# A change to a kernel

A Trainium2 kernel in raw Bass. Each change is traced through the code before it is run; then its result is given, and at the end why.

## The inputs

From the reference program:

~~~python
D_MODEL = 1024
BATCH = 1
SEQ = 512
DEPTH = 1
PLE_DIM = 256
SSD_WIDTH = D_MODEL // 2
ATT_WIDTH = D_MODEL - SSD_WIDTH
MIX_WIDTH = SSD_WIDTH + ATT_WIDTH
SSD_HEAD_DIM = 64
SSD_HEADS = SSD_WIDTH // SSD_HEAD_DIM
SSD_GROUPS = 2
SSD_STATE = 128
SSD_CONV = 4
SSD_CHUNK = 128
SSD_CONV_CH = SSD_WIDTH + 2 * SSD_GROUPS * SSD_STATE
SSD_NORM_EPS = 1e-5
ATT_HEAD_DIM = 64
ATT_HEADS = ATT_WIDTH // (2 * ATT_HEAD_DIM)
Q_BLOCK = 128
SUBLN_EPS = 1e-5
OFF_Z = 0
OFF_XBC = OFF_Z + SSD_WIDTH
OFF_DT = OFF_XBC + SSD_CONV_CH
OFF_Q = OFF_DT + SSD_HEADS
OFF_K = OFF_Q + ATT_WIDTH
OFF_V = OFF_K + ATT_WIDTH
IN_PROJ = OFF_V + ATT_WIDTH
N_EXPERTS = 32
TOP_K = 4
D_EXPERT = D_MODEL
SWIGLU_LIMIT = 7.0
SWIGLU_ALPHA = 1.702
EXPERT_BLOCK = 128
NORM_EPS = 1e-6
kernel_name = 'hybrid_ssd_diffattn_moe_ple'
~~~

The reference program's inputs, by name, type and shape:

~~~text
x: float32 [1, 512, 1024]
p: float32 [1, 1, 512, 256]
g_mix: float32 [1, 1024]
w_in: float32 [1, 1024, 3080]
conv_w: float32 [1, 4, 1024]
conv_b: float32 [1, 1024]
dt_bias: float32 [1, 8]
a_log: float32 [1, 8]
d_skip: float32 [1, 8]
ssd_norm_w: float32 [1, 512]
lam_q1: float32 [1, 64]
lam_k1: float32 [1, 64]
lam_q2: float32 [1, 64]
lam_k2: float32 [1, 64]
subln_w: float32 [1, 128]
w_out: float32 [1, 1024, 1024]
g_ffn: float32 [1, 1024]
w_router: float32 [1, 1024, 32]
b_router: float32 [1, 32]
w_up: float32 [1, 32, 1024, 2048]
b_up: float32 [1, 32, 2048]
w_down: float32 [1, 32, 1024, 1024]
b_down: float32 [1, 32, 1024]
g_ple: float32 [1, 1024]
w_ple_gate: float32 [1, 1024, 1024]
w_ple_proj: float32 [1, 256, 1024]
g_final: float32 [1024]
~~~

## The kernel

This version passes the check below. Parts that the changes do not touch are left out, as marked.

~~~python
import math
from contextlib import ExitStack
import concourse.bass as bass
from concourse import mybir
F32 = mybir.dt.float32
F32R = mybir.dt.float32r
I32 = mybir.dt.int32
U32 = mybir.dt.uint32
ALU = mybir.AluOpType
ACT = mybir.ActivationFunctionType
AX = mybir.AxisListType.X
P = 128
BANK = 512
# ... lines 14 to 21 left out
N_PARAMS = 8
# ... lines 23 to 25 left out
def hybrid_ssd_diffattn_moe_ple_kernel(
    nc, x, p, g_mix, w_in, conv_w, conv_b, dt_bias, a_log, d_skip, ssd_norm_w,
    lam_q1, lam_k1, lam_q2, lam_k2, subln_w, w_out, g_ffn, w_router, b_router,
    w_up, b_up, w_down, b_down, g_ple, w_ple_gate, w_ple_proj, g_final, out,
):
    T, D = x.shape[1], x.shape[2]
    NT = T // P
    KD = D // P
    PLE = p.shape[3]
    SSD_W = ssd_norm_w.shape[1]
    NH = dt_bias.shape[1]
    HP = SSD_W // NH
    NG = 2
    HG = NH // NG
# ... lines 40 to 42 left out
    CT = CH // P
    XT = SSD_W // P
    ATT_W = D - SSD_W
    AH = 4
    DH = lam_q1.shape[1]
    VH = 2 * DH
    E = w_router.shape[2]
    TOPK = 4
    OFF_Z, OFF_XBC = 0, SSD_W
    OFF_DT = OFF_XBC + CH
    OFF_Q = OFF_DT + NH
    OFF_K = OFF_Q + ATT_W
    OFF_V = OFF_K + ATT_W
    B = P
    EXTRA = T * TOPK // B
# ... lines 58 to 61 left out
    UP_CHUNKS, DOWN_CHUNKS = KD, KD // 2
# ... lines 63 to 65 left out
    SPLITS = UP_SPLIT + DOWN_SPLIT
    PARTS = 3
    assert len(SPLITS) % PARTS == 0 and len(DOWN_SPLIT) == PARTS
# ... lines 69 to 74 stand in the diff
    hn_rows = nc.dram_tensor("hn_rows", (T, D), F32).ap()
    y_rows = nc.dram_tensor("y_rows", (T * TOPK, D), F32).ap()
    x_v = x.rearrange("b (j p) d -> p (b j) d", p=P)
# ... lines 78 to 80 left out
    w_in_v = w_in.rearrange("o (k p) n -> p (o k) n", p=P)
# ... lines 82 to 85 left out
    with ctx:
        place = {}
        def sb(name, shape, dt=F32):
            place[name] = -(-nc.sbuf_base // 32) * 32
            return ctx.enter_context(nc.sbuf_tensor(name, shape, dt))
        def sem(name):
            return ctx.enter_context(nc.semaphore(name))
        ring = sb("ring", [P, SLOTS, SLOT])
        xres = sb("xres", [P, NT, D])
        hT = sb("hT", [P, KD, T])
        xbcT = sb("xbcT", [P, CT, T])
        qkT = sb("qkT", [P, 2 * AH, T])
        zs = sb("zs", [P, NT, SSD_W])
        vt = sb("vt", [P, NT, ATT_W])
        work = sb("work", [P, 4608])
        ident = sb("ident", [P, P])
        upper = sb("upper", [P, P])
        strict = sb("strict", [P, P])
        ones = sb("ones", [P, P])
        attmask = sb("attmask", [P, P])
# ... lines 106 to 112 stand in the diff
        alog = sb("alog", [P, NH])
        dskip = sb("dskip", [P, NH])
        normw = sb("normw", [P, SSD_W])
# ... lines 116 to 121 stand in the diff
        ssq = sb("ssq", [P, 20])
        rstd = sb("rstd", [P, 20])
        dts = sb("dts", [P, 12, NT * NH])
# ... lines 125 to 137 left out
        def over(name, host, at, cols):
            return nc.alloc_sbuf_tensor_at(name, [P, cols], F32R, offset=place[host] + 4 * at)
        w_hi = [over(f"w_hi{b}", "ring", (RING + 2 * b) * SLOT, SLOT) for b in range(PARTS)]
# ... lines 141 to 146 stand in the diff
        bias_tab = over("bias_tab", "hT", 0, 3 * D)
        up_hot = sb("up_hot", [2 * E, B], F32R)
        down_hot = sb("down_hot", [2 * E, B], F32R)
        def carve(buf, at, shape):
            n = 1
            for s in shape:
                n *= s
            v = buf[:, at:at + n]
            if len(shape) == 2:
                v = v.rearrange("p (a b) -> p a b", a=shape[0])
            if len(shape) == 3:
# ... lines 158 to 163 stand in the diff
        b_tok = carve(work, 3 * SSD_W, [NG * NS])
        cb_mask = carve(work, 3 * SSD_W + 256, [NG, P])
        seg = carve(work, 4 * SSD_W, [NH, P])
        prevT = carve(work, 6 * SSD_W, [SSD_W])
        yrow = carve(work, 7 * SSD_W, [SSD_W])
        ysq = carve(work, 8 * SSD_W, [SSD_W])
        probs = carve(work, 0, [2, 2, T])
        wgt = carve(work, 4 * T, [2, T])
        wgtT = carve(work, 6 * T, [2, T])
        logits = carve(work, 2048, [NT, E])
        top8 = carve(work, 2176, [NT, 8])
        topi_u = carve(work, 2208, [NT * 8]).bitcast(U32).rearrange("p (a b) -> p a b", a=NT)
        topi = carve(work, 2240, [NT, 8])
        chosen = carve(work, 2272, [NT, E])
        rankv = carve(work, 2400, [NT, E])
        onehot = carve(work, 2528, [NT, E])
        small = carve(work, 2656, [64])
        counts = carve(work, 2720, [E])
        extra = carve(work, 2752, [E])
        cum = carve(work, 2784, [E])
        blk_e = carve(work, 2816, [EXTRA])
        blk_b = carve(work, 2848, [EXTRA])
        sel = carve(work, 2880, [EXTRA, E])
        sel2 = carve(work, 2880 + EXTRA * E, [EXTRA, E])
# ... lines 188 to 190 left out
        gate_s, up_s, sig_s = [carve(qk_flat, q * D, [D]) for q in range(3)]
        bias_rows = qk_flat[:, D:4 * D]
        x_whole = carve(vt_flat, 0, [len(UP_WHOLE), B])
        a_whole = carve(vt_flat, 2 * B, [2 * len(DOWN_WHOLE), B])
        gfin = vt_flat[:, D:2 * D]
        wrt = carve(zs_flat, 0, [KD, E])
        gffn = zs_flat[:, KD * E:KD * E + D]
        xg = zs_flat[:, 0:D]
        yg = zs_flat[:, D:2 * D]
        slot_hot = carve(work, 0, [NT, B])
        hT_flat = hT[:, :, :].rearrange("p a b -> p (a b)")
        xbc_flat = xbcT[:, :, :].rearrange("p a b -> p (a b)")
        p_rows = carve(vt_flat, 0, [NT, PLE])
        pT = carve(hT_flat, 3 * D, [2, T])
        w_proj_s = carve(work, 2 * D, [2, D])
        pw = carve(hT_flat, 0, [NT, D])
        gple = vt_flat[:, 0:D]
        sig_t = carve(qk_flat, D, [2, D])
        squares = carve(qk_flat, 0, [D])
        lam_prod = carve(work, 4 * D, [2, DH])
        lamv = carve(work, 4 * D + 2 * DH, [4, DH])
        iota_i = work[:, 4 * D + 6 * DH:4 * D + 6 * DH + P].bitcast(I32)
        osq = xbcT[:, 0, :]
        orow = xbcT[:, NT:2 * NT, :]
        out_row = carve(zs_flat, 0, [2, D])
        def dense(slot):
            return ring[:, slot, :].rearrange("p (k n) -> p k n", k=KD)
        ps = ctx.enter_context(nc.psum_tensor("ps", [P, 8, BANK], F32))
        x_loaded = [sem(f"x_loaded{j}") for j in range(NT)]
        gain_loaded = sem("gain_loaded")
        params_loaded = sem("params_loaded")
# ... lines 222 to 226 left out
        slot_loaded = [sem(f"slot_loaded{s}") for s in range(SLOTS)]
        up_loaded = [sem(f"up_loaded{k}") for k in range(UP_CHUNKS)]
        down_loaded = [sem(f"down_loaded{c}") for c in range(DOWN_CHUNKS)]
        consts_ready = sem("consts_ready")
        squared = sem("squared")
# ... lines 232 to 237 stand in the diff
        bias_ready = sem("bias_ready")
        projected = sem("projected")
# ... lines 240 to 336 left out
        N_PROJ_CH = CT
        G_Z = CT
# ... lines 339 to 344 stand in the diff
            if k in UP_WHOLE:
                eng.wait_ge(up_used, i * UP_CHUNKS + k + 1)
# ... lines 347 to 357 left out
        def _(sp):
            for j in range(NT):
                sp.dma_start(xres[:, j, :], x_v[:, j, :]).then_inc(x_loaded[j], 16)
            sp.wait_ge(gain_loaded, 16)
# ... lines 362 to 372 stand in the diff
                             ).then_inc(up_loaded[k], 16)
            def load_down(e, c):
                rows = slice(c * 2 * P, (c + 1) * 2 * P)
                src = (w_down[0, e, rows, :] if isinstance(e, int)
# ... lines 377 to 388 stand in the diff
            sp.dma_start(gffn, g_ffn.to_broadcast([P, D])).then_inc(gffn_loaded, 16)
            sp.wait_ge(attended, UNITS)
            for q in range(2):
                rows = slice(q * E, (q + 1) * E)
                sp.dma_start(bias_rows[rows, 0:2 * D], b_up[0]).then_inc(bias_rows_loaded, 16)
                sp.dma_start(bias_rows[rows, 2 * D:3 * D], b_down[0]).then_inc(bias_rows_loaded, 16)
            sp.dma_start(p_rows, p.rearrange("o b (j p) c -> p (o b j) c", p=P)).then_inc(p_loaded, 16)
            sp.dma_start(gfin, g_final.rearrange("(a n) -> a n", a=1).to_broadcast([P, D])).then_inc(tail_loaded, 16)
            for j in range(NT):
                sp.wait_ge(normed, NT + j + 1)
                sp.dma_start(hn_v[:, j, :], hrow[:, j % 2, :]).then_inc(hn_stored[j], 16)
            def load_block(i, e, before):
                for k in range(UP_CHUNKS):
                    if k >= RING:
                        wait_up_free(sp, i, k - RING)
                    elif k + RING < UP_CHUNKS:
                        wait_up_free(sp, i - 1, k + RING)
                    elif is_static(i, 2):
# ... lines 407 to 429 left out
            for c in range(4):
# ... lines 431 to 434 left out
                sp.dma_start(ring[:, c, :].rearrange("p (f n) -> p f n", f=2),
                             w_gate_v[:, 2 * c:2 * c + 2, :]).then_inc(slot_loaded[c], 16)
            sp.wait_ge(down_used, (n - 1) * DOWN_CHUNKS + 1)
            sp.dma_start(gple, g_ple.to_broadcast([P, D])).then_inc(gple_loaded, 16)
            sp.wait_ge(scattered, n * 16)
            for j in range(NT):
# ... lines 441 to 443 left out
                sp.dma_start(ring[:, s:s + 2, :].rearrange("p a n -> p (a n)"), y_v[j]).then_inc(y_loaded[j % Y_BUFS], 16)
# ... lines 445 to 450 left out
        def _(pool):
# ... lines 452 to 476 left out
            pool.reg_mov(last_token, T - 1)
            last_row = pool.alloc_register("last_row")
            pool.reg_mov(last_row, T * TOPK - 1)
# ... lines 480 to 511 left out
        def _(act):
# ... lines 513 to 515 left out
                steps += 1
                ins.then_inc(act_step, 1)
                act.wait_ge(act_step, steps)
# ... lines 519 to 525 stand in the diff
                    act.dma_start(convw_t[:, k, :], conv_w[0, k].rearrange("(t p) -> p t", p=P)).then_inc(params_loaded, 16)
                act.dma_start(dtb[:], row(dt_bias)).then_inc(params_loaded, 16)
                act.dma_start(alog[:], row(a_log)).then_inc(params_loaded, 16)
            def load_late_params():
                with nc.allow_non_contiguous_dma(reason="small parameters by partition"):
                    for dst, src in ((dskip[:], d_skip), (normw[:], ssd_norm_w),
                                     (lamv[:, 0, :], lam_q1), (lamv[:, 1, :], lam_k1), (lamv[:, 2, :], lam_q2),
                                     (lamv[:, 3, :], lam_k2), (subln[:], subln_w), (brt[:], b_router)):
                        act.dma_start(dst, row(src)).then_inc(late_params_loaded, 16)
            def square_of_tile(col, j):
                if col >= 1:
                    act.wait_ge(squared, col)
                nc.scalar.activation(squares, xres[:, j, :], ACT.Square,
                                     accum_out=ssq[:, col:col + 1]).then_inc(squared, 1)
# ... lines 540 to 555 stand in the diff
            nc.scalar.activation(dts[:, 4, :], dts[:, 3, :], ACT.Ln).then_inc(dt_l, 1)
            act.wait_ge(lam_dots, 1)
            nc.scalar.activation(lam_s[:, 2:4], lam_s[:, 0:2], ACT.Exp).then_inc(lam_exps, 1)
            def copy_group(g):
                act.wait_ge(projected, g + 1)
                bank = ps[:, g % 2, :]
                if g < G_QK:
                    ins = nc.scalar.activation(zs[:, g - G_Z, :], bank, ACT.Silu)
                elif g < G_QK + AH:
                    ins = nc.scalar.activation(qkT[:, g - G_QK, :], bank, ACT.Copy, scale=float(DH) ** -0.5)
                elif g < G_V:
                    ins = nc.scalar.activation(qkT[:, g - G_QK, :], bank, ACT.Copy)
                else:
                    ins = nc.scalar.activation(vt[:, g - G_V, :], bank, ACT.Copy)
# ... lines 570 to 575 stand in the diff
            for c in range(NT):
                act.wait_ge(seg_ready, c + 1)
                nc.scalar.activation(seg, seg, ACT.Exp).then_inc(seg_exp, 1)
# ... lines 579 to 584 stand in the diff
                    act.wait_ge(y_root, c)
                for q in range(NG):
                    ins = nc.scalar.activation(ysq[:, q * half:(q + 1) * half], yrow[:, q * half:(q + 1) * half],
                                               ACT.Square, accum_out=ssq[:, 16 + q:17 + q])
                    ins.then_inc(y_squared, 1)
                act.wait_ge(y_mean, c + 1)
# ... lines 591 to 596 stand in the diff
                                     ACT.Copy).then_inc(mix_copied, 1)
            def exp_unit(u):
                nk = (u // AH + 1) * P
# ... lines 600 to 607 left out
            def copy_w(u):
# ... lines 609 to 612 left out
                nc.scalar.activation(wgtT[:, u % 2, 0:nk], ps[:, 4 + u % 2, 0:nk], ACT.Copy).then_inc(w_copied, 1)
# ... lines 614 to 620 left out
            def copy_o(b):
                act.wait_ge(mix_turned, NT + b + 1)
                nc.scalar.activation(hT[:, XT:KD, b * P:(b + 1) * P], ps[:, 6 + b % 2, :].rearrange("p (k t) -> p k t", k=AH),
                                     ACT.Copy).then_inc(mix_copied, 1)
# ... lines 625 to 640 left out
            def split_hi(i, q, after_loop=False):
# ... lines 642 to 648 left out
                elif is_static(i, 1):
# ... lines 650 to 655 left out
                if is_up:
                    act.wait_ge(up_loaded[chunk], 16 * (i + 1))
                    nc.scalar.activation(w_hi[b][:], ring[:, chunk % RING, :], ACT.Copy).then_inc(up_hi, 1)
                else:
                    act.wait_ge(down_loaded[chunk], 16 * i)
                    nc.scalar.activation(w_hi[b][:], ring[:, 2 + chunk, :], ACT.Copy).then_inc(down_hi, 1)
# ... lines 662 to 664 left out
            def copy_y(i):
# ... lines 666 to 668 left out
                nc.scalar.activation(yg.rearrange("p (a n) -> p a n", a=2), ps[:, 4:6, :], ACT.Copy).then_inc(y_ready, 1)
            turned = ps[:, 6:8, :].rearrange("p a (k n) -> p (a k) n", n=B)
            def copy_x(i):
                act.wait_ge(x_turned, i + 1)
                nc.scalar.activation(x_whole, turned[:, UP_WHOLE[0]:KD:UP_WHOLE[1] - UP_WHOLE[0], :], ACT.Copy).then_inc(xT_hi_ready, 1)
                nc.scalar.activation(xT_hi, turned, ACT.Copy).then_inc(xT_hi_ready, 1)
            def copy_a(i):
                act.wait_ge(a_turned, i + 1)
                nc.scalar.activation(a_whole, turned[:, 0:2 * len(DOWN_WHOLE), :], ACT.Copy).then_inc(aT_hi_ready, 1)
                nc.scalar.activation(aT_hi, turned, ACT.Copy).then_inc(aT_hi_ready, 1)
# ... lines 679 to 694 left out
            nc.scalar.activation(bias_tab[0:2 * E, :], bias_rows[0:2 * E, :], ACT.Copy).then_inc(bias_hi, 1)
# ... lines 696 to 707 left out
            copy_a(n_blocks - 1)
            for q in range(len(UP_SPLIT), len(SPLITS)):
# ... lines 710 to 716 stand in the diff
                b = 2 * (j % 2)
                nc.scalar.activation(pw[:, j, :].rearrange("p (a n) -> p a n", a=2), ps[:, b:b + 2, :], ACT.Copy).then_inc(pw_copied, 1)
# ... lines 719 to 730 left out
            def copy_gate_input(j):
                act.wait_ge(norm_turned, 2 * NT + j + 1)
                b = 4 + 2 * (j % 2)
                nc.scalar.activation(gT[j % 2][0], ps[:, b:b + 2, :].rearrange("p a (k t) -> p (a k) t", k=4),
                                     ACT.Copy).then_inc(gT_hi_ready, 1)
# ... lines 736 to 762 left out
        def _(pe):
            mm = nc.tensor.matmul
            def turn_rows(stage, j):
                s = stage * NT + j
                pe.wait_ge(normed, s + 1)
                if s % NT >= 2:
                    pe.wait_ge(norm_copied, s - 1)
                for k in range(KD):
                    last = nc.tensor.transpose(ps[:, 4 + 2 * (j % 2) + k // 4, (k % 4) * P:(k % 4 + 1) * P],
                                               hrow[:, j % 2, k * P:(k + 1) * P], ident[:])
                last.then_inc(norm_turned, 1)
# ... lines 774 to 776 left out
            def project(g):
                if g >= 2:
                    if g - 2 < G_Z:
                        pe.wait_ge(conv_done, g - 1)
# ... lines 781 to 815 stand in the diff
            mm(ps[:, 3, 0:NT * NH], upper[:], adt, start=True, stop=True)
            mm(ps[:, 3, NT * NH:2 * NT * NH], ones[:], adt, start=True, stop=True).then_inc(cum_ready, 1)
            def ssd_turn(c):
                tok = slice(c * P, (c + 1) * P)
# ... lines 820 to 826 left out
                for t in range(XT):
                    nc.tensor.transpose(ps[:, 2, t * P:(t + 1) * P], xbcT[:, t, tok], ident[:])
                for q in range(NG):
                    nc.tensor.transpose(ps[:, 3, q * P:(q + 1) * P], xbcT[:, XT + q, tok], ident[:])
                for q in range(NG):
                    mm(ps[:, 3, (NG + q) * P:(NG + q + 1) * P], xbcT[:, XT + q, tok], xbcT[:, XT + NG + q, tok],
                       start=True, stop=True)
                for h in range(NH):
                    last = mm(ps[:, 4 + h // HG, (h % HG) * P:(h % HG + 1) * P],
                              dts[:, 6, c * NH + h:c * NH + h + 1].to_broadcast([P, P]), upper[:], start=True, stop=True)
                last.then_inc(ssd_turned, 1)
            def ssd_sum(c):
                tok = slice(c * P, (c + 1) * P)
# ... lines 840 to 842 left out
                for h in range(NH):
                    mm(ps[:, 6, h * HP:(h + 1) * HP], seg[:, h, :], xdt[:, h * HP:(h + 1) * HP], start=True, stop=True)
                if c >= 1:
                    for q in range(NG):
                        mm(ps[:, 7, q * HG * HP:(q + 1) * HG * HP], xbcT[:, XT + NG + q, tok],
                           prevT[:, q * HG * HP:(q + 1) * HG * HP], start=True, stop=True)
                for q in range(NG):
                    last = mm(ps[:, 2, q * HG * HP:(q + 1) * HG * HP], b_tok[:, q * NS:(q + 1) * NS],
                              xdec[:, q * HG * HP:(q + 1) * HG * HP], start=True, stop=True)
                last.then_inc(ssd_summed, 1)
            g = G_QK
            for c in range(NT):
                ssd_turn(c)
                for _ in range(PER_CHUNK - 1):
                    project(g)
                    g += 1
                ssd_sum(c)
                project(g)
                g += 1
            for c in range(NT):
# ... lines 863 to 867 left out
                for t in range(XT):
                    last = nc.tensor.transpose(ps[:, 6 + c % 2, t * P:(t + 1) * P], zs[:, c, t * P:(t + 1) * P], ident[:])
                last.then_inc(mix_turned, 1)
            pe.wait_ge(proj_copied, N_GROUPS - G_Z)
            def score(u):
                b, h = u // AH, u % AH
                nk = (b + 1) * P
                for j in range(2):
                    if u >= 2:
                        pe.wait_ge(expd, 2 * (u - 2) + j + 1)
                    half = slice(j * DH, (j + 1) * DH)
                    mm(ps[:, (u % 2) * 2 + j, 0:nk], qkT[half, h, b * P:(b + 1) * P], qkT[half, AH + h, 0:nk],
                       start=True, stop=True).then_inc(scored, 1)
            def turn_w(u):
# ... lines 882 to 885 left out
                for k in range(b + 1):
                    last = nc.tensor.transpose(ps[:, 4 + u % 2, k * P:(k + 1) * P], wgt[:, u % 2, k * P:(k + 1) * P], ident[:])
                last.then_inc(w_turned, 1)
            def attend(u):
# ... lines 890 to 896 left out
                for k in range(b + 1):
                    last = mm(ps[:, 6 + b % 2, h * VH:(h + 1) * VH], wgtT[:, u % 2, k * P:(k + 1) * P],
                              vt[:, k, h * VH:(h + 1) * VH], start=(k == 0), stop=(k == b))
                last.then_inc(attended, 1)
            def turn_o(b):
# ... lines 902 to 904 left out
                for h in range(AH):
                    last = nc.tensor.transpose(ps[:, 6 + b % 2, h * P:(h + 1) * P], orow[:, b, h * VH:(h + 1) * VH], ident[:])
# ... lines 907 to 916 left out
            def project_mix(j, ks):
                for c in range(4):
                    w = dense(OUT_SLOT + c)
                    for k in ks:
                        last = mm(ps[:, 2 * (j % 2) + c // 2, (c % 2) * WCOL:(c % 2 + 1) * WCOL],
                                  hT[:, k, j * P:(j + 1) * P], w[:, k, :], start=(k == 0 and c % 2 == 0),
# ... lines 923 to 929 stand in the diff
            turn_o(1)
            for j in range(NT):
# ... lines 932 to 934 left out
                last = project_mix(j, range(XT if j == 0 else 0, KD))
# ... lines 936 to 942 left out
            pe.wait_ge(norm_copied, 2 * NT)
            pe.wait_ge(mixed_added, NT)
            pe.wait_ge(router_loaded, 16)
            for j in range(NT):
                for k in range(KD):
                    last = mm(ps[:, 0, j * E:(j + 1) * E], xbcT[:, k, j * P:(j + 1) * P], wrt[:, k, :],
                              start=(k == 0), stop=(k == KD - 1))
            last.then_inc(routed, 1)
            pe.wait_ge(p_loaded, 16)
            for j in range(NT):
                for k in range(2):
                    last = nc.tensor.transpose(ps[:, 2 + k, j * P:(j + 1) * P], p_rows[:, j, k * P:(k + 1) * P], ident[:])
            last.then_inc(p_turned, 1)
            pe.wait_ge(chosen_ready, 1)
            for j in range(NT):
                for i in range(j + 1):
                    mm(ps[:, 1, j * E:(j + 1) * E], (strict if i == j else ones)[:], chosen[:, i, :],
                       start=(i == 0), stop=(i == j))
            for i in range(NT):
                last = mm(ps[:, 1, NT * E:(NT + 1) * E], ones[:], chosen[:, i, :], start=(i == 0), stop=(i == NT - 1))
            last.then_inc(placed, 1)
            def sum_idx(i):
# ... lines 965 to 969 left out
                for j in range(NT):
                    last = mm(ps[:, 6, 0:1], slot_hot[:, j, :], val_tab[:, j, bass.ds(i, 1)], start=(j == 0), stop=(j == NT - 1))
                last.then_inc(idx_summed, 1)
            def turn_rows_of(rows, done):
                for k in range(KD):
                    last = nc.tensor.transpose(ps[:, 6 + k // 4, (k % 4) * B:(k % 4 + 1) * B], rows[:, k * P:(k + 1) * P], ident[:])
                last.then_inc(done, 1)
# ... lines 977 to 1058 left out
            def project_p(j):
                if j >= 2:
                    pe.wait_ge(pw_copied, j - 1)
                for h in range(2):
                    for k in range(2):
                        last = mm(ps[:, 2 * (j % 2) + h, :], pT[:, k, j * P:(j + 1) * P], w_proj_s[:, k, h * BANK:(h + 1) * BANK],
                                  start=(k == 0), stop=(k == 1))
                last.then_inc(pw_done, 1)
            def project_gate(j, chunks):
                if chunks[0] == 0:
                    pe.wait_ge(norm_copied, 2 * NT + j + 1)
# ... lines 1070 to 1073 left out
                hi, lo = gT[j % 2]
                for c in chunks:
                    if j == 0:
                        pe.wait_ge(gate_lo_ready, c + 1)
                    for f in range(2):
                        k = 2 * c + f
                        for part, (x_part, w_part) in enumerate(((hi, gate_hi[c]), (lo, gate_hi[c]), (hi, gate_lo[c]))):
                            for h in range(2):
                                last = mm(ps[:, 2 * (j % 2) + h, :], x_part[:, k, :], w_part[:, f * D + h * BANK:f * D + (h + 1) * BANK],
                                          start=(k == 0 and part == 0), stop=(k == KD - 1 and part == 2))
# ... lines 1084 to 1095 left out
        def _(dve):
# ... lines 1097 to 1103 left out
            def heads(table):
                return table.unsqueeze(2).to_broadcast([P, NH, HP])
            def by_head(a):
                return a.rearrange("p (h e) -> p h e", h=NH)
            def rms(col, n, eps):
                dve.wait_ge(squared, col + 1)
                v.tensor_scalar(ssq[:, col:col + 1], ssq[:, col:col + 1], 1.0 / n, eps, ALU.mult, ALU.add).then_inc(scaled, 1)
                dve.wait_ge(rooted, col + 1)
                link(v.reciprocal(rstd[:, col:col + 1], rstd[:, col:col + 1]))
            def norm_rows(stage, j, col=None):
                s = stage * NT + j
                col = s if col is None else col
                rms(col, D, NORM_EPS)
                if j >= 2:
# ... lines 1118 to 1147 stand in the diff
                link(v.tensor_scalar(xbcT[:, t, :], u, convw_t[:, CONV - 1, t:t + 1], convb_t[:, t:t + 1], ALU.mult, ALU.add))
                for k in range(CONV - 1):
                    back = CONV - 1 - k
                    ins = v.scalar_tensor_tensor(xbcT[:, t, back:T], u[:, 0:T - back], convw_t[:, k, t:t + 1],
                                                 xbcT[:, t, back:T], ALU.mult, ALU.add)
# ... lines 1153 to 1160 stand in the diff
                                 dtb[:].unsqueeze(1).to_broadcast([P, NT, NH]), ALU.add))
            link(v.tensor_scalar(d[2], d[0], -1.0, None, ALU.mult))
            v.tensor_tensor(d[1], d[0], d[2], ALU.min).then_inc(dt_pre, 1)
# ... lines 1164 to 1177 left out
            v.tensor_tensor(d[6].rearrange("p (j h) -> p j h", h=NH), d[0].rearrange("p (j h) -> p j h", h=NH),
                            alog[:].unsqueeze(1).to_broadcast([P, NT, NH]), ALU.mult).then_inc(adt_ready, 1)
# ... lines 1180 to 1188 left out
            link(v.tensor_tensor(lam_s[:, 0:1], lam_s[:, 2:3], lam_s[:, 3:4], ALU.subtract))
# ... lines 1190 to 1192 left out
            link(v.tensor_copy(dts[:, 8, :], ps[:, 3, 0:NHT]))
            link(v.tensor_copy(dts[:, 10, :], ps[:, 3, NHT:2 * NHT]))
# ... lines 1195 to 1200 stand in the diff
            for c in range(NT):
                dve.wait_ge(ssd_turned, c + 1)
                link(v.tensor_copy(xs_tok, ps[:, 2, :]))
                link(v.tensor_copy(b_tok, ps[:, 3, 0:NG * NS]))
                v.tensor_tensor(cb_mask, ps[:, 3, NG * NS:].rearrange("p (q l) -> p q l", q=NG),
                                upper[:].unsqueeze(1).to_broadcast([P, NG, P]), ALU.mult).then_inc(ssd_read, 1)
                dve.wait_ge(ssd_read, c + 1)
                for h in range(NH):
                    ins = v.tensor_scalar(seg[:, h, :], ps[:, 4 + h // HG, (h % HG) * P:(h % HG + 1) * P],
                                          dts[:, 11, c * NH + h:c * NH + h + 1], 0.0, ALU.add, ALU.min)
                    if h < NH - 1:
# ... lines 1212 to 1217 left out
                for q in range(NG):
                    ins = v.tensor_tensor(seg[:, q * HG:(q + 1) * HG, :], seg[:, q * HG:(q + 1) * HG, :],
                                          cb_mask[:, q:q + 1, :].to_broadcast([P, HG, P]), ALU.mult)
# ... lines 1221 to 1241 left out
                link(v.reciprocal(att_s[:, 0, 0:NG], rstd[:, 16:16 + NG]))
                for q in range(NG):
                    cols = slice(q * half, (q + 1) * half)
                    ins = v.scalar_tensor_tensor(zs[:, c, cols], yrow[:, cols], att_s[:, 0, q:q + 1], normw[:, cols],
                                                 ALU.mult, ALU.mult)
# ... lines 1247 to 1252 stand in the diff
                nk = (b + 1) * P
                for j in range(2):
# ... lines 1255 to 1259 left out
            def weigh(u):
# ... lines 1261 to 1268 left out
                v.scalar_tensor_tensor(wgt[:, u % 2, 0:nk], probs[:, u % 2, 0, 0:nk], a[:, 4:5], wgt[:, u % 2, 0:nk],
                                       ALU.mult, ALU.subtract).then_inc(weighed, 1)
# ... lines 1271 to 1273 left out
            def norm_o(b):
                for h in range(AH):
                    cols = slice(h * VH, (h + 1) * VH)
                    ins = v.scalar_tensor_tensor(orow[:, b, cols], orow[:, b, cols], o_inv[:, b * AH + h:b * AH + h + 1],
# ... lines 1278 to 1296 left out
            for j in range(NT):
                dve.wait_ge(mixed, j + 1)
                xj = xres[:, j, :].rearrange("p (a n) -> p a n", a=2)
# ... lines 1300 to 1307 stand in the diff
                for j in range(NT):
                    ins = v.tensor_scalar(slot_hot[:, j, :], iota[:, 0:B], pos_tab[:, j, bass.ds(i, 1)], None, ALU.is_equal)
# ... lines 1310 to 1320 left out
            def copy_x(i):
                dve.wait_ge(xT_hi_ready, 2 * (i + 1))
                v.tensor_tensor(xT_lo, turned, xT_hi, ALU.subtract).then_inc(xT_ready, 1)
            def copy_a(i):
                dve.wait_ge(aT_hi_ready, 2 * (i + 1))
                v.tensor_tensor(aT_lo, turned, aT_hi, ALU.subtract).then_inc(aT_ready, 1)
            def split_lo(i, q):
                chunk, b = SPLITS[q], q % PARTS
                if q < len(UP_SPLIT):
                    dve.wait_ge(up_hi, i * len(UP_SPLIT) + q + 1)
                    v.tensor_tensor(w_lo[b][:], ring[:, chunk % RING, :], w_hi[b][:], ALU.subtract).then_inc(up_lo, 1)
                else:
                    q -= len(UP_SPLIT)
                    dve.wait_ge(down_hi, (i - 1) * len(DOWN_SPLIT) + q + 1)
                    v.tensor_tensor(w_lo[b][:], ring[:, 2 + chunk, :], w_hi[b][:], ALU.subtract).then_inc(down_lo, 1)
            def mark_expert(i, dst, done):
                expert = float(i) if isinstance(i, int) else block_expert_f[0:2 * E, bass.ds(i, 1)]
                v.tensor_scalar(dst[:], expert_of[0:2 * E, :].to_broadcast([2 * E, B]), expert, None, ALU.is_equal).then_inc(done, 1)
# ... lines 1339 to 1346 left out
            def clamp(i):
                dve.wait_ge(up_used, UP_CHUNKS * (i + 1))
                four = [g_or_u.rearrange("p (a n) -> p a n", a=4) for g_or_u in (gate_s, up_s)]
                v.tensor_scalar(four[0], ps[:, 0:4, 0:BANK:2], SWIGLU_LIMIT, None, ALU.min).then_inc(gate_clamped, 1)
                v.tensor_scalar(four[1], ps[:, 0:4, 1:BANK:2], -SWIGLU_LIMIT, SWIGLU_LIMIT, ALU.max, ALU.min).then_inc(up_clamped, 1)
# ... lines 1352 to 1434 left out
            v.tensor_tensor(bias_tab[E:2 * E, :], bias_rows[E:2 * E, :], bias_tab[E:2 * E, :], ALU.subtract).then_inc(bias_ready, 1)
            split_lo(0, 0)
            dve.wait_ge(routed, 1)
            v.tensor_tensor(logits, ps[:, 0, 0:NT * E].rearrange("p (j e) -> p j e", e=E),
                            brt[:].unsqueeze(1).to_broadcast([P, NT, E]), ALU.add).then_inc(logits_read, 1)
# ... lines 1440 to 1444 left out
            v.tensor_tensor(gates[:], top8[:, :, 0:TOPK], top8[:, :, 0:1].to_broadcast([P, NT, TOPK]),
                            ALU.subtract).then_inc(top_shifted, 1)
            link(v.tensor_copy(topi, topi_u))
            for r in range(TOPK):
                dst = chosen if r == 0 else onehot
# ... lines 1450 to 1471 left out
            dve.wait_ge(norm_turned, 2 * NT)
# ... lines 1473 to 1494 left out
            def split_gate(c):
                dve.wait_ge(gate_hi_ready, c + 1)
                v.tensor_tensor(gate_lo[c][:], ring[:, c, :], gate_hi[c][:], ALU.subtract).then_inc(gate_lo_ready, 1)
# ... lines 1498 to 1511 left out
            def copy_gate_input(j):
                dve.wait_ge(gT_hi_ready, j + 1)
                b = 4 + 2 * (j % 2)
                v.tensor_tensor(gT[j % 2][1], ps[:, b:b + 2, :].rearrange("p a (k t) -> p (a k) t", k=4), gT[j % 2][0],
                                ALU.subtract).then_inc(norm_copied, 1)
            def add_ple(j):
                dve.wait_ge(gate_sig, j + 1)
                link(v.tensor_tensor(sig_t[:, j % 2, :], pw[:, j, :], sig_t[:, j % 2, :], ALU.mult))
                v.tensor_tensor(xres[:, j, :], xres[:, j, :], sig_t[:, j % 2, :], ALU.add).then_inc(ple_added, 1)
            def norm_x3(j):
# ... lines 1522 to 1525 left out
                v.scalar_tensor_tensor(out_row[:, j % 2, :], xres[:, j, :], rstd[:, s:s + 1], gfin, ALU.mult, ALU.mult).then_inc(out_ready, 1)
# ... lines 1527 to 1565 left out
~~~

## The check

Each version is built for the chip and then run in the instruction-level simulator with its race detector on. The run must end, and the outputs must be finite and agree with the reference within bounds. A version can fail by a data race, a semaphore race, a deadlock, NaN or inf, wrong values, a read of memory that it has not written, or a refusal by the build. The simulator fills memory that was never written with NaN and refuses most reads of bytes that still belong to an earlier tile.

## Change 1, to the kernel above

~~~diff
--- before.py
+++ after.py
@@ -69,6 +69,8 @@
     SLOT = 2048
     SLOTS = 12
     RING = 6
+    IN_CHUNKS, IN_RING = 12, 4
+    IN_PARTS = 3
     OUT_SLOT = 8
     Y_BUFS = 2
     WCOL = SLOT // KD
@@ -106,7 +108,6 @@
         iota = sb("iota", [P, P])
         token4_i = sb("token4_i", [P, NT], I32)
         token4 = sb("token4", [P, NT])
-        gmix_t = sb("gmix_t", [P, KD])
         convw_t = sb("convw_t", [P, CONV, CT])
         convb_t = sb("convb_t", [P, CT])
         dtb = sb("dtb", [P, NH])
@@ -116,6 +117,8 @@
         subln = sb("subln", [P, VH])
         brt = sb("brt", [P, E])
         wdt = sb("wdt", [P, KD, NH])
+        wdt_hi = sb("wdt_hi", [P, KD, NH], F32R)
+        wdt_lo = sb("wdt_lo", [P, KD, NH], F32R)
         expert_of = sb("expert_of", [P, 1])
         expert_tmp = sb("expert_tmp", [P, 1])
         expert_i = sb("expert_i", [P, 1], I32)
@@ -141,6 +144,10 @@
         w_lo = [over(f"w_lo{b}", "ring", (RING + 2 * b + 1) * SLOT, SLOT) for b in range(PARTS)]
         xT_hi, xT_lo, aT_hi, aT_lo = [over(name, "xbcT", q * D, D).ap().rearrange("p (k n) -> p k n", n=B)
                                       for q, name in enumerate(("xT_hi", "xT_lo", "aT_hi", "aT_lo"))]
+        in_hi = [over(f"in_hi{b}", "ring", (IN_RING + 2 * b) * SLOT, SLOT) for b in range(IN_PARTS)]
+        in_lo = [over(f"in_lo{b}", "ring", (IN_RING + 2 * b + 1) * SLOT, SLOT) for b in range(IN_PARTS)]
+        h_hi = over("h_hi", "hT", 0, KD * T).ap().rearrange("p (k t) -> p k t", k=KD)
+        h_lo = over("h_lo", "ring", (IN_RING + 2 * IN_PARTS) * SLOT, KD * T).ap().rearrange("p (k t) -> p k t", k=KD)
         gate_lo = [over(f"gate_lo{c}", "ring", c * SLOT, SLOT) for c in range(4)]
         gate_hi = [w_hi[1], w_lo[1], w_hi[2], w_lo[2]]
         gT = [(xT_hi, xT_lo), (aT_hi, aT_lo)]
@@ -158,6 +165,8 @@
                 v = v.rearrange("p (a b c) -> p a b c", a=shape[0], b=shape[1])
             return v
         hrow = carve(work, 0, [2, D])
+        gmix = carve(work, 2 * D, [D])
+        dt_rows = work[0:NH, 3 * D:3 * D + T]
         xs_tok = carve(work, 0, [SSD_W])
         xdt = carve(work, SSD_W, [SSD_W])
         xdec = carve(work, 2 * SSD_W, [SSD_W])
@@ -232,6 +241,13 @@
         scaled = sem("scaled")
         rooted = sem("rooted")
         normed = sem("normed")
+        h_hi_ready = sem("h_hi_ready")
+        in_hi_ready = sem("in_hi_ready")
+        in_lo_ready = sem("in_lo_ready")
+        wdt_hi_ready = sem("wdt_hi_ready")
+        wdt_lo_ready = sem("wdt_lo_ready")
+        dt_by_head = sem("dt_by_head")
+        dt_rows_ready = sem("dt_rows_ready")
         norm_turned = sem("norm_turned")
         norm_copied = sem("norm_copied")
         bias_hi = sem("bias_hi")
@@ -339,6 +355,8 @@
         G_QK = G_Z + NT
         G_V = G_QK + 2 * AH
         N_GROUPS = G_V + NT
+        Z_CHUNKS, V_CHUNKS = (4, 5), (10, 11)
+        G_IN = [2 * m + 2 for m in range(4)] + [G_QK] * 2 + [G_QK + 2 * m + 2 for m in range(4)] + [N_GROUPS] * 2
         PER_CHUNK = (N_GROUPS - G_QK) // NT
         UNITS = NT * AH
         def wait_up_free(eng, i, k):
@@ -362,11 +380,19 @@
             sp.wait_ge(params_loaded, 16 * N_PARAMS)
             def load_dense(slot, src, col):
                 sp.dma_start(dense(slot), src[:, :, col:col + WCOL]).then_inc(slot_loaded[slot], 16)
-            cols = ([OFF_XBC + WCOL * i for i in range(4)] + [OFF_Z + WCOL * i for i in range(2)]
-                    + [OFF_Q + WCOL * i for i in range(2)] + [OFF_K + WCOL * i for i in range(2)]
-                    + [OFF_V + WCOL * i for i in range(2)])
-            for s, col in enumerate(cols):
-                load_dense(s, w_in_v, col)
+            for m in range(IN_CHUNKS):
+                if m >= IN_RING:
+                    sp.wait_ge(in_lo_ready, m - IN_RING + 1)
+                slot = m % IN_RING
+                if m in Z_CHUNKS or m in V_CHUNKS:
+                    first, at = (Z_CHUNKS[0], OFF_Z) if m in Z_CHUNKS else (V_CHUNKS[0], OFF_V)
+                    ks = slice((m - first) * KD // 2, (m - first + 1) * KD // 2)
+                    sp.dma_start(ring[:, slot, :].rearrange("p (k n) -> p k n", n=BANK),
+                                 w_in_v[:, ks, at:at + BANK]).then_inc(slot_loaded[slot], 16)
+                elif m < Z_CHUNKS[0]:
+                    load_dense(slot, w_in_v, OFF_XBC + WCOL * m)
+                else:
+                    load_dense(slot, w_in_v, OFF_Q + WCOL * (m - Z_CHUNKS[1] - 1))
             def load_up(e, k):
                 sp.dma_start(ring[:, k % RING, :], w_up[0, e, k * P:(k + 1) * P, :] if isinstance(e, int)
                              else w_up[0, bass.ds(e, 1), k * P:(k + 1) * P, :].rearrange("a p n -> (a p) n")
@@ -377,12 +403,14 @@
                        else w_down[0, bass.ds(e, 1), rows, :].rearrange("a q n -> (a q) n"))
                 sp.dma_start(ring[:, 2 + c, :].rearrange("p (f n) -> p f n", f=2),
                              src.rearrange("(f p) n -> p f n", p=P)).then_inc(down_loaded[c], 16)
-            done = ([2 * i + 2 for i in range(4)] + [G_QK] * 2 + [G_QK + 2 * i + 2 for i in range(4)] + [N_GROUPS] * 2)
             for k in range(RING):
-                sp.wait_ge(projected, done[k])
+                if k < IN_RING:
+                    sp.wait_ge(in_lo_ready, IN_CHUNKS - IN_RING + k + 1)
+                else:
+                    sp.wait_ge(projected, G_IN[9])
                 load_up(0, k)
+            sp.wait_ge(projected, N_GROUPS)
             for c in range(4):
-                sp.wait_ge(projected, done[OUT_SLOT + c])
                 load_dense(OUT_SLOT + c, w_out_v, WCOL * c)
             sp.wait_ge(mix_turned, NT)
             sp.dma_start(wrt, w_router.rearrange("o (k p) e -> p (o k) e", p=P)).then_inc(router_loaded, 16)
@@ -519,7 +547,7 @@
             def row(v):
                 return v.to_broadcast([P, v.shape[1]])
             with nc.allow_non_contiguous_dma(reason="small parameters by partition"):
-                act.dma_start(gmix_t[:], g_mix.rearrange("o (k p) -> p (o k)", p=P)).then_inc(gain_loaded, 16)
+                act.dma_start(gmix, row(g_mix)).then_inc(gain_loaded, 16)
                 act.dma_start(wdt[:], w_in_v[:, :, OFF_DT:OFF_DT + NH]).then_inc(params_loaded, 16)
                 act.dma_start(convb_t[:], conv_b.rearrange("o (k p) -> p (o k)", p=P)).then_inc(params_loaded, 16)
                 for k in range(CONV):
@@ -540,16 +568,36 @@
             def root_of_tile(col):
                 act.wait_ge(scaled, col + 1)
                 nc.scalar.activation(rstd[:, col:col + 1], ssq[:, col:col + 1], ACT.Sqrt).then_inc(rooted, 1)
+            def copy_h(j):
+                act.wait_ge(norm_turned, j + 1)
+                b = 4 + 2 * (j % 2)
+                nc.scalar.activation(h_hi[:, :, j * P:(j + 1) * P], ps[:, b:b + 2, :].rearrange("p a (k t) -> p (a k) t", k=4),
+                                     ACT.Copy).then_inc(h_hi_ready, 1)
+            def split_in(m):
+                if m >= IN_PARTS:
+                    act.wait_ge(projected, G_IN[m - IN_PARTS])
+                act.wait_ge(slot_loaded[m % IN_RING], 16 * (m // IN_RING + 1))
+                nc.scalar.activation(in_hi[m % IN_PARTS][:], ring[:, m % IN_RING, :], ACT.Copy).then_inc(in_hi_ready, 1)
             for j in range(NT):
                 act.wait_ge(x_loaded[j], 16)
                 square_of_tile(j, j)
                 root_of_tile(j)
+                if j >= 2:
+                    copy_h(j - 2)
+            split_in(0)
+            copy_h(2)
+            copy_h(3)
+            split_in(1)
             load_late_params()
             act.wait_ge(params_loaded, 16 * N_PARAMS)
+            nc.scalar.activation(wdt_hi[:], wdt[:], ACT.Copy).then_inc(wdt_hi_ready, 1)
+            split_in(2)
             link(nc.scalar.activation(alog[:], alog[:], ACT.Exp))
             for t in range(CT):
                 act.wait_ge(conv_done, t + 1)
                 nc.scalar.activation(xbcT[:, t, :], xbcT[:, t, :], ACT.Silu).then_inc(conv_silu, 1)
+                if t % 2:
+                    split_in(IN_PARTS + t // 2)
             act.wait_ge(dt_pre, 1)
             nc.scalar.activation(dts[:, 2, :], dts[:, 1, :], ACT.Exp).then_inc(dt_e, 1)
             act.wait_ge(dt_u, 1)
@@ -570,6 +618,8 @@
                 ins.then_inc(proj_copied, 1)
             for g in range(G_Z, G_QK):
                 copy_group(g)
+            split_in(7)
+            split_in(8)
             act.wait_ge(cum_args, 1)
             nc.scalar.activation(dts[:, 8:11, :], dts[:, 8:11, :], ACT.Exp).then_inc(cum_exp, 1)
             g = G_QK
@@ -579,6 +629,8 @@
                 for _ in range(PER_CHUNK - 1):
                     copy_group(g)
                     g += 1
+                if c == 1:
+                    split_in(10)
                 act.wait_ge(y_gated, c + 1)
                 half = SSD_W // NG
                 if c >= 1:
@@ -591,6 +643,10 @@
                 nc.scalar.activation(rstd[:, 16:16 + NG], ssq[:, 16:16 + NG], ACT.Sqrt).then_inc(y_root, 1)
                 copy_group(g)
                 g += 1
+                if c == 0:
+                    split_in(9)
+                elif c == 1:
+                    split_in(11)
             for c in range(NT):
                 act.wait_ge(mix_turned, c + 1)
                 nc.scalar.activation(hT[:, 0:XT, c * P:(c + 1) * P], ps[:, 6 + c % 2, :].rearrange("p (k t) -> p k t", k=XT),
@@ -710,7 +766,7 @@
                 split_hi(n_blocks, q, after_loop=True)
             copy_y(n_blocks - 1)
             def split_gate(c):
-                act.wait_ge(slot_loaded[c], 32)
+                act.wait_ge(slot_loaded[c], 16 * (IN_CHUNKS // IN_RING + 1))
                 nc.scalar.activation(gate_hi[c][:], ring[:, c, :], ACT.Copy).then_inc(gate_hi_ready, 1)
             def copy_pw(j):
                 act.wait_ge(pw_done, j + 1)
@@ -781,35 +837,38 @@
                     else:
                         pe.wait_ge(proj_copied, g - 1 - G_Z)
                 bank = ps[:, g % 2, :]
-                if g < G_Z or G_QK <= g < G_V:
-                    t = g if g < G_Z else g - G_QK + 12
-                    slot = t // 2
-                    w = dense(slot)
-                    if t % 2 == 0:
-                        pe.wait_ge(slot_loaded[slot], 16)
-                    for k in range(KD):
-                        last = mm(bank, w[:, k, (t % 2) * P:(t % 2 + 1) * P], hT[:, k, :], start=(k == 0), stop=(k == KD - 1))
+                by_channel = g < G_Z or G_QK <= g < G_V
+                if by_channel:
+                    chunks, q = ((g if g < G_Z else g - G_QK + 12) // 2,), g % 2
                 else:
-                    first, j = (4, g - G_Z) if g < G_QK else (10, g - G_V)
-                    if j == 0:
-                        pe.wait_ge(slot_loaded[first], 16)
-                        pe.wait_ge(slot_loaded[first + 1], 16)
-                    for s in range(2):
-                        w = dense(first + s)
-                        for k in range(KD):
-                            last = mm(ps[:, g % 2, s * WCOL:(s + 1) * WCOL], hT[:, k, j * P:(j + 1) * P], w[:, k, :],
-                                      start=(k == 0), stop=(k == KD - 1))
+                    chunks, j = (Z_CHUNKS, g - G_Z) if g < G_QK else (V_CHUNKS, g - G_V)
+                pe.wait_ge(in_lo_ready, chunks[-1] + 1)
+                for k in range(KD):
+                    if by_channel:
+                        hi, lo = [w[chunks[0] % IN_PARTS][:, k * WCOL + q * P:k * WCOL + (q + 1) * P] for w in (in_hi, in_lo)]
+                        parts = ((hi, h_hi[:, k, :]), (lo, h_hi[:, k, :]), (hi, h_lo[:, k, :]))
+                    else:
+                        b, at = chunks[2 * k // KD] % IN_PARTS, (k % (KD // 2)) * BANK
+                        hi, lo = h_hi[:, k, j * P:(j + 1) * P], h_lo[:, k, j * P:(j + 1) * P]
+                        w_h, w_l = in_hi[b][:, at:at + BANK], in_lo[b][:, at:at + BANK]
+                        parts = ((hi, w_h), (lo, w_h), (hi, w_l))
+                    for part, (stationary, moving) in enumerate(parts):
+                        last = mm(bank, stationary, moving, start=(k == 0 and part == 0), stop=(k == KD - 1 and part == 2))
                 last.then_inc(projected, 1)
             pe.wait_ge(norm_copied, NT)
             for g in range(CT):
                 project(g)
-            pe.wait_ge(params_loaded, 16 * N_PARAMS)
-            for j in range(NT):
-                for k in range(KD):
-                    last = mm(ps[:, 2, j * NH:(j + 1) * NH], hT[:, k, j * P:(j + 1) * P], wdt[:, k, :],
-                              start=(k == 0), stop=(k == KD - 1))
+            pe.wait_ge(wdt_lo_ready, 1)
+            for k in range(KD):
+                for part, (w, h) in enumerate(((wdt_hi, h_hi), (wdt_lo, h_hi), (wdt_hi, h_lo))):
+                    last = mm(ps[0:NH, 2, :], w[:, k, :], h[:, k, :], start=(k == 0 and part == 0), stop=(k == KD - 1 and part == 2))
+            last.then_inc(dt_by_head, 1)
+            project(G_Z)
+            pe.wait_ge(dt_rows_ready, 1)
+            for j in range(NT):
+                last = nc.tensor.transpose(ps[:, 2, j * NH:(j + 1) * NH], dt_rows[:, j * P:(j + 1) * P], ident[0:NH, 0:NH])
             last.then_inc(dt_projected, 1)
-            for g in range(G_Z, G_QK):
+            for g in range(G_Z + 1, G_QK):
                 project(g)
             pe.wait_ge(adt_ready, 1)
             adt = dts[:, 6, :]
@@ -923,7 +982,7 @@
                                   stop=(k == KD - 1), skip_group_check=True)
                 return last
             for c in range(4):
-                pe.wait_ge(slot_loaded[OUT_SLOT + c], 32)
+                pe.wait_ge(slot_loaded[OUT_SLOT + c], 16)
             pe.wait_ge(expd, 2 * UNITS)
             project_mix(0, range(XT))
             turn_o(0)
@@ -1118,30 +1177,34 @@
                     dve.wait_ge(norm_turned, s - 1)
                 if stage == 1 and j >= 2:
                     dve.wait_ge(hn_stored[j - 2], 16)
-                if stage:
-                    gain = gffn if stage == 1 else gple
-                    ins = v.scalar_tensor_tensor(hrow[:, j % 2, :], xres[:, j, :], rstd[:, col:col + 1], gain, ALU.mult, ALU.mult)
-                else:
-                    ins = v.tensor_scalar(hrow[:, j % 2, :], xres[:, j, :], rstd[:, col:col + 1], None, ALU.mult)
-                ins.then_inc(normed, 1)
-            def norm_copy(stage, j, dst, gain):
-                s = stage * NT + j
-                dve.wait_ge(norm_turned, s + 1)
+                v.scalar_tensor_tensor(hrow[:, j % 2, :], xres[:, j, :], rstd[:, col:col + 1], (gmix, gffn, gple)[stage],
+                                       ALU.mult, ALU.mult).then_inc(normed, 1)
+            def split_h(j):
+                dve.wait_ge(h_hi_ready, j + 1)
                 b = 4 + 2 * (j % 2)
-                src = ps[:, b:b + 2, :].rearrange("p a (k t) -> p (a k) t", k=4)
-                if gain is None:
-                    ins = v.tensor_copy(dst[:, :, j * P:(j + 1) * P], src)
-                else:
-                    ins = v.tensor_tensor(dst[:, :, j * P:(j + 1) * P], src,
-                                          gain[:].unsqueeze(2).to_broadcast([P, KD, P]), ALU.mult)
-                ins.then_inc(norm_copied, 1)
+                v.tensor_tensor(h_lo[:, :, j * P:(j + 1) * P], ps[:, b:b + 2, :].rearrange("p a (k t) -> p (a k) t", k=4),
+                                h_hi[:, :, j * P:(j + 1) * P], ALU.subtract).then_inc(norm_copied, 1)
+            def split_in(m):
+                dve.wait_ge(in_hi_ready, m + 1)
+                v.tensor_tensor(in_lo[m % IN_PARTS][:], ring[:, m % IN_RING, :], in_hi[m % IN_PARTS][:], ALU.subtract).then_inc(in_lo_ready, 1)
+            def norm_copy(j):
+                dve.wait_ge(norm_turned, NT + j + 1)
+                b = 4 + 2 * (j % 2)
+                v.tensor_copy(xbcT[:, :, j * P:(j + 1) * P],
+                              ps[:, b:b + 2, :].rearrange("p a (k t) -> p (a k) t", k=4)).then_inc(norm_copied, 1)
             dve.wait_ge(gain_loaded, 16)
             norm_rows(0, 0)
-            for j in range(NT):
-                if j + 1 < NT:
-                    norm_rows(0, j + 1)
-                norm_copy(0, j, hT, gmix_t)
-            dve.wait_ge(params_loaded, 16 * N_PARAMS)
+            norm_rows(0, 1)
+            for j in range(2):
+                split_h(j)
+                norm_rows(0, j + 2)
+            split_in(0)
+            split_h(2)
+            split_h(3)
+            split_in(1)
+            split_in(2)
+            dve.wait_ge(wdt_hi_ready, 1)
+            v.tensor_tensor(wdt_lo[:], wdt[:], wdt_hi[:], ALU.subtract).then_inc(wdt_lo_ready, 1)
             for t in range(CT):
                 dve.wait_ge(projected, t + 1)
                 u = ps[:, t % 2, :]
@@ -1153,8 +1216,12 @@
                     if k < CONV - 2:
                         link(ins)
                 ins.then_inc(conv_done, 1)
+                if t % 2:
+                    split_in(IN_PARTS + t // 2)
             NHT = NT * NH
             d = [dts[:, i, :] for i in range(12)]
+            dve.wait_ge(dt_by_head, 1)
+            v.tensor_copy(dt_rows, ps[0:NH, 2, :]).then_inc(dt_rows_ready, 1)
             dve.wait_ge(dt_projected, 1)
             link(v.tensor_tensor(d[0].rearrange("p (j h) -> p j h", h=NH),
                                  ps[:, 2, 0:NHT].rearrange("p (j h) -> p j h", h=NH),
@@ -1195,6 +1262,8 @@
             link(v.tensor_scalar(dts[:, 11, :], d[8], -1.0, None, ALU.mult))
             v.tensor_tensor(dts[:, 9, :], d[10], d[8], ALU.subtract).then_inc(cum_args, 1)
             dve.wait_ge(cum_exp, 1)
+            split_in(7)
+            split_in(8)
             def hcol(i, c):
                 return dts[:, i, c * NH:(c + 1) * NH]
             half = SSD_W // NG
@@ -1247,6 +1316,11 @@
                     if q < NG - 1:
                         link(ins)
                 ins.then_inc(y_ssd_ready, 1)
+                if c == 0:
+                    split_in(9)
+                elif c == 1:
+                    split_in(10)
+                    split_in(11)
                 dve.wait_ge(y_ssd_ready, c + 1)
             def max_unit(u):
                 b = u // AH
@@ -1300,8 +1374,8 @@
                 v.tensor_tensor(xj, ps[:, 2 * (j % 2):2 * (j % 2) + 2, :], xj, ALU.add).then_inc(mixed_added, 1)
                 norm_rows(1, j)
                 if j >= 1:
-                    norm_copy(1, j - 1, xbcT, None)
-            norm_copy(1, NT - 1, xbcT, None)
+                    norm_copy(j - 1)
+            norm_copy(NT - 1)
             def hot(i):
                 if not isinstance(i, int) or i >= 1:
                     dve.wait_ge(idx_summed, i)
~~~

### Trace

1. The hunks, in order.
- Constants: `IN_CHUNKS, IN_RING = 12, 4` and `IN_PARTS = 3`.
- `gmix_t` removed; `wdt_hi` and `wdt_lo` added.
- `in_hi`/`in_lo` over ring slots 4..9, `h_lo` over slots 10..11, `h_hi` over `hT`.
- `gmix` and `dt_rows` carved from `work`.
- Seven new semaphores; the `G_IN` table.
- SP: twelve loads through slots 0..3, with new waits for `load_up` and `w_out`.
- ACT: the gain as a row; `copy_h`, `split_in`, the `wdt_hi` copy; the `split_gate` count.
- PE: three-part F32R projection, dt by head through bank 2, the `w_out` wait lowered to 16.
- DVE: gain in `norm_rows`; `split_h`, `split_in`, `wdt_lo`, `dt_rows`; the `norm_copy` signature.

2. Sizes. T=512, D=1024, NT=4, KD=8, NH=8, CT=8. A slot is 2048 words. `h_lo` has 8*512 = 4096 words, exactly slots 10 and 11; `in_lo2` ends at slot 9, so nothing overlaps inside this phase. SBUF grows by two tensors of 256 bytes less one of 32, which is small. `gmix` takes `work` columns 2048..3071 and `dt_rows` 3072..3583. `hrow` ends at 2047, and `lamv` and `iota_i` lie above 4096. `prevT` shares 3072..3583, but DVE writes `dt_rows`, PE consumes it, and DVE waits on `dt_projected` before going on. These places close.

3. Parameters. Does removing `dve.wait_ge(params_loaded, 16 * N_PARAMS)` leave `convw_t` unordered? DVE now has `dve.wait_ge(wdt_hi_ready, 1)`, and ACT issues that copy after `act.wait_ge(params_loaded, 16 * N_PARAMS)`. The order carries over. The gain row is covered by `dve.wait_ge(gain_loaded, 16)`.

4. The opening on ACT, run by hand. The loop is `square_of_tile(j, j)`, `root_of_tile(j)`, `if j >= 2: copy_h(j - 2)`.
- j=0: the square increments `squared` to 1; the root has `act.wait_ge(scaled, 1)`, then `rooted` becomes 1.
- j=1: `squared` 2, wait `scaled` >= 2, `rooted` 2.
- j=2: `squared` 3, then `act.wait_ge(scaled, col + 1)` with col=2, so `scaled` >= 3. Only after this does `copy_h(0)` stand in the stream; it increments `h_hi_ready` to 1.

5. The opening on DVE, run by hand. `norm_rows(0, 0)` calls `rms(0, ...)`: `scaled` 1, wait `rooted` 1, `normed` 1. `norm_rows(0, 1)` gives `scaled` 2 and `normed` 2; it needs no turn wait because j < 2. Then comes the loop `for j in range(2): split_h(j)` followed by `norm_rows(0, j + 2)`. At j=0, `split_h(0)` begins with `dve.wait_ge(h_hi_ready, 1)`. The instruction raising `scaled` to 3 is in `rms(2, ...)`, inside `norm_rows(0, 2)`, behind that wait.

6. Can either wait be met otherwise? ACT at j=2 needs `scaled` = 3. The printed increment is `ALU.mult, ALU.add).then_inc(scaled, 1)` in `rms`, a DVE instruction, and only columns 0 and 1 have passed. DVE needs `h_hi_ready` = 1, whose only printed increment is in `copy_h` on ACT. ACT cannot reach `copy_h(0)` past `root_of_tile(2)`. PE does transpose rows 0 and 1, so `norm_turned` reaches 2, but that helps neither wait. The Trainium skill's PSUM page gives the ScalarE and VectorE queues as strict FIFO, so nothing later passes the blocked instruction. ACT and DVE wait on each other for ever. The replaced DVE code had `norm_rows(0, j + 1)` before each `norm_copy` and needed no ACT copy, so it had no such cycle.

7. Could the numbers be off by one? `root_of_tile(col)` waits for col+1, and `rms` increments once per column: three increments are needed for col 2, and two precede `split_h(0)`. `split_h(j)` waits for j+1, so it needs the first `copy_h`. There is no slack and no dependence on timing.

8. The input ring, assuming the start were passed. m=4 goes to slot 0 after `in_lo_ready` >= 1; `split_in(4)` waits `slot_loaded[0]` >= 32. m=8 waits 5 and is read at 48. m=11 goes to slot 3 after 8. Part buffers: `split_in(3)` waits `projected` >= 2, `split_in(6)` 8, `split_in(7)` 12, `split_in(9)` 14, `split_in(11)` 18, each the end of the chunk three earlier. The counts agree.

9. The SSD interleave. Groups 12..14 run in c=0, 15..17 in c=1, 18..20 in c=2. Group 18 needs chunk 9, split by DVE at the end of c=0. Group 20 needs `in_lo_ready` >= 12; DVE splits 10 and 11 at the end of c=1, and ACT's `split_in(11)` needs `projected` 18, which PE raises at the end of c=1. No second cycle shows there.

10. Later users of the ring. `load_up(0, k)` for k<4 waits 9+k, the last split from slot k. Slots 4 and 5 wait `projected` 20, the last use of part 0. Slots 8..11 wait 24. Slots 8..11 get no input load, so `slot_loaded[OUT_SLOT + c]` reaches 16 with `w_out`. `split_gate` wants 64: three input loads plus the gate load. All agree.

11. dt through bank 2. `wdt_hi[:, k, :]` is a 128x8 stationary operand and writes `ps[0:NH, 2, :]`, 512 words, one bank. DVE copies it to `dt_rows` after `dt_by_head`. PE waits `dt_rows_ready` before transposing [8, 128] blocks back into bank 2 with `ident[0:NH, 0:NH]`. In between `project(G_Z)` uses bank 0. The bank is never shared at once.

12. Weighing. Rings, counts and overlays in steps 8 to 11 are consistent. The fault in steps 4 to 6 is certain on every schedule and is met in the first normalisation, before any projection: ACT's third `root_of_tile` waits on DVE's third `rms`, and DVE's `split_h(0)` waits on ACT's `copy_h(0)` queued behind that root. The forecast is a deadlock.

Verdict before the run: it deadlocks (chance of passing: 2 in 100).

### Result

The version deadlocked.

~~~text
DeadlockException: Deadlock detected!
simulate(): machine quiescent with 10 timeline(s) still parked — deadlock:
  Core 0: ACT waits for DVE, DVE waits for ACT.
  The program has branches, so an instruction said to be still to come may never run.
  Core 0: ACT is stuck at I-580 (Activation, kernel.py:570): scaled (Sem137) is 2 and must be >= 3. DVE I-3624 (TensorScalarPtr, kernel.py:1169) would add 1, but comes 1 instruction after I-3622, where DVE is stuck; 13 more instructions would add to it.
  Core 0: DVE is stuck at I-3622 (TensorTensor, kernel.py:1185): h_hi_ready (Sem140) is 0 and must be >= 1. ACT I-582 (Activation, kernel.py:574) would add 1, but comes 1 instruction after I-580, where ACT is stuck; 3 more instructions would add to it.
  Core 0: PL is stuck at I-483 (EventSemaphore, just before kernel.py:513): hn_stored0 (Sem194) is 0 and must be >= 16. SP I-129 (DMACopy, kernel.py:427) would add 16, but comes 26 instructions after I-86, where SP is stuck.
  Core 0: SP is stuck at I-86 (DMACopy, kernel.py:390): in_lo_ready (Sem142) is 0 and must be >= 1. DVE I-3640 (TensorTensor, kernel.py:1189) would add 1, but comes 10 instructions after I-3622, where DVE is stuck; 11 more 
~~~

## Trying a fix

Steps 4 to 6 found this fault: `scaled` stands at 2 where ACT needs 3, and `h_hi_ready` at 0 where DVE needs 1. Running `norm_rows(0, j + 2)` before `split_h(j)` supplies the third `scaled` first, restoring the earlier DVE order without touching ACT.

~~~diff
--- before.py
+++ after.py
@@ -1197,6 +1197,6 @@
             norm_rows(0, 1)
             for j in range(2):
+                norm_rows(0, j + 2)
                 split_h(j)
-                norm_rows(0, j + 2)
             split_in(0)
             split_h(2)
~~~

ACT's third root now gets `scaled` 3, and `copy_h(0)` follows it. `norm_rows(0, 2)` needs only `norm_turned` 1 before it rewrites `hrow`, and PE's third turn still waits for `split_h(0)`. Row 3 repeats this pattern one count later. The remaining risk lies in code the deadlock hid: the F32R overlays, the dt path through bank 2, and left-out users of the ring. The printed counts agree, so a pass is likely. Chance of passing: 85 in 100.

The patched version passed the check.

The run confirms that the swap ends the deadlock and that the rest runs through in the simulator; the patched version was not run on a chip. The patch cures the order. It does not bring back "the earlier DVE order", which copied row 0 before normalising row 2. All of the change stays, but `split_h(0)` now waits behind row 2's normalisation. By the printed code, calling `copy_h(j - 2)` before `root_of_tile(j)` on ACT instead would also break the cycle.

## Why change 1 failed

The deciding rule is that ScalarE and VectorE each run their queue strictly in order, which comes from the Trainium skill's PSUM page; the waits come from the code. A wait cannot be met when the increment it needs stands behind a second wait, and the increment that the second wait needs stands behind the first. Before the change, the only wait inside `norm_copy` was on PE's `norm_turned`, so the copy of a row needed no ACT instruction that stood behind the root of a row which DVE had still to scale. The same unsatisfiable waits would hang a chip too (not run).

The trace in hindsight. The forecast was right, and steps 4 to 6 decided it.

Step 6 has one false detail. It says the old DVE code had `norm_rows(0, j + 1)` "before each `norm_copy`". The guard `if j + 1 < NT` puts it before three of the four; the last has none. The conclusion there stands, since that code's copies waited on no ACT copy.

Step 6 limited itself to printed increments, and PE's calls of `turn_rows` for these tiles are left out; the message confirms the suppliers it names. The ring and interleave counts of steps 8 to 11 recount correctly, and the patched version, which keeps that code, met no second deadlock in the simulator.

To carry over. When a change adds or moves waits between engines whose loops overlap several rows, write out each engine's instruction order for the first trips. A supplier may stand behind a wait on another engine, as long as following the waits from supplier to supplier comes to an end and never leads back to an instruction that stands behind the first wait or behind any wait already followed.
